# A change to a kernel

A Trainium2 kernel in raw Bass. Each change is traced through the code before it is run; then its result is given, and at the end why.

## The inputs

From the reference program:

~~~python
D_MODEL = 1024
BATCH = 1
SEQ = 256
DEPTH = 1
D_MIX = D_MODEL
GLA_HEADS = 4
GLA_HEAD_V = (D_MIX // 2) // GLA_HEADS
GLA_HEAD_K = GLA_HEAD_V // 2
GLA_GATE_RANK = 16
GLA_GATE_TAU = 16.0
GLA_CHUNK = 64
MOBA_HEADS = 4
MOBA_HEAD_DIM = (D_MIX - GLA_HEADS * GLA_HEAD_V) // MOBA_HEADS
MOBA_BLOCK = 256
MOBA_TOPK = 3
MOBA_QUERY_GROUP = 8
ROPE_THETA = 10000.0
D_FF = -(-8 * D_MODEL // (3 * 256)) * 256
EPS = 1e-6
GLA_QK = GLA_HEADS * GLA_HEAD_K
GLA_V = GLA_HEADS * GLA_HEAD_V
MOBA_W = MOBA_HEADS * MOBA_HEAD_DIM
IN_SIZES = (GLA_QK, GLA_QK, GLA_V, GLA_V, GLA_GATE_RANK, MOBA_W, MOBA_W, MOBA_W)
IN_OFFSETS = tuple(int(o) for o in np.cumsum((0,) + IN_SIZES))
D_IN_PROJ = IN_OFFSETS[-1]
kernel_name = "hymba_gla_moba_hybrid_block"
_drawn_inputs = setup_inputs
def setup_inputs(seed: int = 0) -> dict:
    key = jax.random.key(seed)
    ks = jax.random.split(key, 16)
    f32 = jnp.float32
    nrm = lambda k, shape, fan: jax.random.normal(k, shape, f32) * (fan ** -0.5)
    gain = lambda k, shape: 1.0 + 0.02 * jax.random.normal(k, shape, f32)
    x = jax.random.normal(ks[0], (BATCH, SEQ, D_MODEL), f32)
    offsets = jax.random.randint(ks[1], (BATCH, 1), 0, 1024, dtype=jnp.int32)
    positions = (offsets + jnp.arange(SEQ, dtype=jnp.int32)[None, :]).astype(jnp.int32)
    return {
        "x": x,
        "positions": positions,
        "norm1_gain": gain(ks[2], (DEPTH, D_MODEL)),
        "w_in": nrm(ks[3], (DEPTH, D_MODEL, D_IN_PROJ), D_MODEL),
        "w_gate_up": nrm(ks[4], (DEPTH, GLA_GATE_RANK, GLA_QK), GLA_GATE_RANK),
        "b_gate": 0.1 * jax.random.normal(ks[5], (DEPTH, GLA_QK), f32),
        "gla_out_gain": gain(ks[6], (DEPTH, GLA_HEAD_V)),
        "moba_out_gain": gain(ks[7], (DEPTH, MOBA_HEAD_DIM)),
        "w_out": nrm(ks[8], (DEPTH, D_MIX, D_MODEL), D_MIX),
        "norm2_gain": gain(ks[9], (DEPTH, D_MODEL)),
        "w_ffn_gate": nrm(ks[10], (DEPTH, D_MODEL, D_FF), D_MODEL),
        "w_ffn_up": nrm(ks[11], (DEPTH, D_MODEL, D_FF), D_MODEL),
        "w_ffn_down": nrm(ks[12], (DEPTH, D_FF, D_MODEL), D_FF),
        "final_norm_gain": gain(ks[13], (D_MODEL,)),
    }
def setup_inputs(seed=0):
    import zlib
    import numpy as np
    out = dict(_drawn_inputs(seed))
    spreads = {}
    factors = {'b_gate': 3.565,
     'gla_out_gain': 7.518,
     'moba_out_gain': 4.533,
     'norm2_gain': 4.757,
     'final_norm_gain': 2.75}
    for name, (base, spread) in spreads.items():
        noise = np.random.default_rng([zlib.crc32(name.encode()), seed]).standard_normal(out[name].shape)
        drawn = base * np.exp(spread * noise) if base else spread * noise
        out[name] = __import__('jax').numpy.asarray(drawn.astype(out[name].dtype))
    for name, factor in factors.items():
        out[name] = (out[name] * factor).astype(out[name].dtype)
    return out
~~~

## The kernel

This version passes the check below. Parts that the changes do not touch are left out, as marked.

~~~python
from contextlib import ExitStack
import numpy as np
import concourse.bass as bass
from concourse import mybir
P = 128
SEQ, D = 256, 1024
T = SEQ // P
KC = D // P
HEADS = 4
DV = 128
DK = 64
PAIRS = HEADS // 2
CHUNK = 64
CHUNKS = SEQ // CHUNK
RANK = 16
TAU = 16.0
QK = HEADS * DK
W = HEADS * DV
HALF = DV // 2
D_FF = 2816
EPS = 1e-6
ROPE_THETA = 10000.0
GQK, GV, GR, LOW, MQ, MK, MV = np.cumsum([0, 2 * QK, W, W, RANK, W, W]).tolist()
BLOCKS = (GQK, MQ, MK, MV, GV, GR)
FF = 256
PHASES = D_FF // FF
UNIT = 2048
RAW, RING = 3, 6
IN_UNITS, OUT_UNITS = 2 * len(BLOCKS), 4
PHASE0 = IN_UNITS + OUT_UNITS
UNITS = PHASE0 + 3 * PHASES
LOOPED = (PHASES - 3) // 2
LOW_COPIES = [P, KC, P // (2 * RANK), RANK]
SCALE = float(DV) ** -0.5
GATE_UP_BANKS = ((0, 3), (2, 3))
X2T_BANKS = (0, 3, 1, 2)
MASKED = -3.0e38
PI_BELOW = float(np.nextafter(np.float32(np.pi), np.float32(0)))
MAGIC = 1.5 * 2.0 ** 23
NORM1_ROW, NORM2_ROW, GLA_ROW, MOBA_ROW, GAIN_ROWS = 0, KC, 2 * KC, 2 * KC + 1, 2 * KC + 2
TWO_PI_BITS, TWO_PI_SCALE = 0x6487ED5110B4611A62633145C, 96
# ... lines 42 to 45 left out
        part = rest // grain * grain
# ... lines 47 to 49 left out
def phase_unit(j):
    return PHASE0 + 3 * j - (1 if j else 0)
def fill(u):
    return u // RAW + (1 if u % RAW else 0)
def build_block(nc, x, positions, norm1_gain, w_in, w_gate_up, b_gate, gla_out_gain, moba_out_gain,
                w_out, norm2_gain, w_ffn_gate, w_ffn_up, w_ffn_down, final_norm_gain, inv_freq, out):
    f32, f32r, i32 = mybir.dt.float32, mybir.dt.float32r, mybir.dt.int32
    ALU = mybir.AluOpType
    ACT = mybir.ActivationFunctionType
    AX = mybir.AxisListType
    with ExitStack() as ctx:
        def sb(name, shape, dt=f32):
            return ctx.enter_context(nc.sbuf_tensor(name, [P, *shape], dt))
        def sem(name):
            return ctx.enter_context(nc.semaphore(name))
        acc = ctx.enter_context(nc.psum_tensor("acc", [P, 4, 512], f32))
        aux = ctx.enter_context(nc.psum_tensor("aux", [P, 4, 512], f32))
        raw = sb("raw", [RAW, UNIT])
        w_hi = sb("w_hi", [RING, UNIT], f32r)
        w_lo = sb("w_lo", [RING, UNIT], f32r)
        x_sb = sb("x_sb", [T, D])
        aT_hi = sb("aT_hi", [KC, SEQ], f32r)
        aT_lo = sb("aT_lo", [KC, SEQ], f32r)
        pT_hi = sb("pT_hi", [2, SEQ], f32r)
        pT_lo = sb("pT_lo", [2, SEQ], f32r)
        ident = sb("ident", [P])
# ... lines 76 to 82 left out
        minus_half = sb("minus_half", [2 * HEADS])
# ... lines 84 to 89 left out
        cos_t = sb("cos_t", [T, HALF])
        sin_t = sb("sin_t", [T, HALF])
        ss = sb("ss", [2, T])
        ss_f = sb("ss_f", [T, 2])
        ms = sb("ms", [3, T])
        rstd = sb("rstd", [3, T])
        ss_h = sb("ss_h", [2, 2 * HEADS])
# ... lines 97 to 114 left out
        reuse_f = sb("reuse_f", [2048])
# ... lines 116 to 121 left out
        gain_f = reuse_a[:, :]
# ... lines 123 to 132 left out
        out_sb = reuse_e[:, :].rearrange("p (t n) -> p t n", t=T)
# ... lines 134 to 140 left out
        probT = reuse_f[:, 0:1536].rearrange("p (b h q) -> p b h q", b=3, h=HEADS)
        silu_r = reuse_f[:, 0:1024].rearrange("p (t h v) -> p t h v", t=T, h=HEADS)
        ang, turns, turns_lo, sin_arg = (reuse_e[:, n * T * HALF:(n + 1) * T * HALF] for n in range(4))
        x_loaded = [sem(f"x_loaded_{t}") for t in range(T)]
        rows_loaded = sem("rows_loaded")
        norm1_loaded = sem("norm1_loaded")
        low_loaded = sem("low_loaded")
        bias_loaded = sem("bias_loaded")
        first_loaded = [sem(f"first_loaded_{n}") for n in range(2)]
        up_loaded = sem("up_loaded")
        pos_loaded = sem("pos_loaded")
        gain_f_loaded = sem("gain_f_loaded")
        raw_loaded = [sem(f"raw_loaded_{s}") for s in range(RAW)]
        out_stored = sem("out_stored")
        consts_built = sem("consts_built")
        ident_built = sem("ident_built")
# ... lines 157 to 161 left out
        xT_in_psum = sem("xT_in_psum")
        xT_hi_ready = sem("xT_hi_ready")
        xT_lo_ready = sem("xT_lo_ready")
        first_hi_ready = sem("first_hi_ready")
        first_lo_ready = sem("first_lo_ready")
# ... lines 167 to 169 left out
        hi_ready = sem("hi_ready")
        lo_ready = sem("lo_ready")
        unit_used = sem("unit_used")
        ss_ready = sem("ss_ready")
        rstd_ready = sem("rstd_ready")
# ... lines 175 to 178 left out
        tile0_in_psum = sem("tile0_in_psum")
# ... lines 180 to 225 left out
        down_in_psum = sem("down_in_psum")
        x3_ready = sem("x3_ready")
        x3_sums_ready = sem("x3_sums_ready")
        gained = sem("gained")
        out_left_ready = sem("out_left_ready")
        out_right_ready = sem("out_right_ready")
        block = ctx.enter_context(nc.Block())
        @block.sync
        def _(sp):
            for t in range(T):
                sp.dma_start(x_sb[:, t, :], x[0, t * P:(t + 1) * P, :]).then_inc(x_loaded[t], 16)
            def load_unit(slot, parts):
                for dst, src in parts:
                    sp.dma_start(dst, src).then_inc(raw_loaded[slot], 16)
            def rows_unit(slot, w, row, n_rows, col, width):
                buf = raw[:, slot, :].rearrange("p (k n) -> p k n", k=n_rows)
# ... lines 242 to 250 left out
            def down_unit(slot, j):
                buf = raw[:, slot, :].rearrange("p (k n) -> p k n", k=2)
                load_unit(slot, [(buf[:, k, :], w_ffn_down[0, bass.ds(j * FF + k * P, P), :]) for k in range(2)])
            def raw_free(u):
                if isinstance(u, int) and u == RAW:
                    sp.wait_ge(first_lo_ready, 4)
                else:
                    sp.wait_ge(lo_ready, u - RAW)
            buf = raw[:, 0, :].rearrange("p (k n) -> p k n", k=4)
            for h in range(2):
                sp.dma_start(buf[:, 2 * h:2 * h + 2, :], w_in[0, 2 * h * P:2 * (h + 1) * P, BLOCKS[0]:BLOCKS[0] + 512]
                             .rearrange("(k p) n -> p k n", p=P)).then_inc(first_loaded[h], 16)
            sp.dma_start(low_raw[:, :, :], w_in[0, :, LOW:LOW + RANK].rearrange("(k p) n -> p k n", p=P)).then_inc(low_loaded, 16)
            for u in range(1, RAW):
                rows_unit(u, w_in[0], (u % 2) * 4 * P, 4, BLOCKS[u // 2], 512)
            for row, n_rows, src in ((NORM2_ROW, KC, norm2_gain.rearrange("l (k p) -> (l k) p", p=P)),
                                     (GLA_ROW, 1, gla_out_gain), (MOBA_ROW, 1, moba_out_gain)):
                sp.dma_start(other_rows[row - KC:row - KC + n_rows, :], src).then_inc(rows_loaded, 16)
            for n in range(2):
                sp.dma_start(w_up[n * RANK:(n + 1) * RANK, :], w_gate_up[0]).then_inc(up_loaded, 16)
# ... lines 271 to 293 left out
            raw_free(UNITS - 1)
            down_unit((UNITS - 1) % RAW, PHASES - 1)
            for t in range(T):
                halves = ((out_left_ready, slice(0, 512)), (out_right_ready, slice(512, D)))
                for ready, cols in (halves if t else halves[::-1]):
                    sp.wait_ge(ready, t + 1)
                    sp.dma_start(out[0, t * P:(t + 1) * P, cols], out_sb[:, t, cols]).then_inc(out_stored, 16)
            sp.wait_ge(out_stored, 16 * 2 * T)
        @block.gpsimd
        def _(pool):
            n_seq = [0]
            def then(ins):
                n_seq[0] += 1
                ins.then_inc(pool_seq, 1)
                pool.wait_ge(pool_seq, n_seq[0])
            with nc.allow_non_contiguous_dma(reason="256 positions, one per partition and tile"):
                pool.dma_start(pos_i[:, :], positions.rearrange("b (t p) -> p (b t)", p=P)).then_inc(pos_loaded, 16)
            pool.dma_start(freq[:, :], inv_freq.to_broadcast([P, HALF])).then_inc(pos_loaded, 16)
            then(nc.gpsimd.memset(ident[:, :], 0.0))
            nc.gpsimd.affine_select(out=ident[:, :], in_=ident[:, :], compare_op=ALU.not_equal, fill=1.0, base=0,
                                    pattern=[[-1, P]], channel_multiplier=1).then_inc(ident_built, 1)
            nc.gpsimd.memset(half_pi[:, :], float(np.pi / 2))
            nc.gpsimd.memset(one[:, :], 1.0)
            nc.gpsimd.memset(qdT[:, :, :, :], 0.0)
# ... lines 318 to 337 left out
            def wide_rstd(norm, t):
                pool.wait_ge(ss_ready, norm * T + t + 1)
                then(nc.gpsimd.tensor_scalar(ms[:, norm, t:t + 1], ss[:, norm, t:t + 1], 1.0 / D, EPS, ALU.mult, ALU.add))
                nc.gpsimd.tensor_tensor(rstd[:, norm, t:t + 1], ms[:, norm, t:t + 1], minus_half[:, 0:1],
                                        ALU.pow).then_inc(rstd_ready, 1)
# ... lines 343 to 349 left out
            for group in range(2):
                pool.wait_ge(ms_h_ready, group + 1)
                nc.gpsimd.tensor_tensor(rstd_h[:, group, :], ms_h[:, group, :], minus_half[:, :],
                                        ALU.pow).then_inc(rstd_h_ready, 1)
            for t in range(T):
                wide_rstd(1, t)
            for t in range(T):
                pool.wait_ge(x3_sums_ready, 2 * t + 1)
                then(nc.gpsimd.tensor_scalar(ms[:, 2, t:t + 1], ss_f[:, t, 0:1], 1.0 / D, EPS, ALU.mult, ALU.add))
                pool.wait_ge(x3_sums_ready, 2 * t + 2)
                then(nc.gpsimd.tensor_scalar(ss_f[:, t, 1:2], ss_f[:, t, 1:2], 1.0 / D, ms[:, 2, t:t + 1], ALU.mult, ALU.add))
                nc.gpsimd.tensor_tensor(rstd[:, 2, t:t + 1], ss_f[:, t, 1:2], minus_half[:, 0:1],
                                        ALU.pow).then_inc(rstd_ready, 1)
        @block.tensor
        def _(pe):
            def product(dst, k, t, right_hi, right_lo, first, last, left_hi=aT_hi, left_lo=aT_lo):
                tok = slice(t * P, (t + 1) * P)
                nc.tensor.matmul(dst, left_hi[:, k, tok], right_hi, start=first, stop=False)
                nc.tensor.matmul(dst, left_hi[:, k, tok], right_lo, start=False, stop=False)
                return nc.tensor.matmul(dst, left_lo[:, k, tok], right_hi, start=False, stop=last)
            def unit_ready(u):
                pe.wait_ge(hi_ready, u)
                pe.wait_ge(lo_ready, u)
            def weights(slot, width, k, lo=0, hi=None):
                hi = width if hi is None else hi
                return (w_hi[:, slot, k * width + lo:k * width + hi], w_lo[:, slot, k * width + lo:k * width + hi])
            pe.wait_ge(ident_built, 1)
            pe.wait_ge(norm1_loaded, 16)
            nc.tensor.transpose(acc[:, 3, NORM1_ROW:NORM1_ROW + KC], gain_rows[0:KC, :],
                                ident[0:KC, 0:KC]).then_inc(gains_in_psum, 1)
            def warm_up(n):
                for _ in range(n):
                    nc.tensor.transpose(acc[:, 2, 0:P], ident[:, :], ident[:, :])
            warm_up(4)
            for t in range(T):
                pe.wait_ge(x_loaded[t], 16)
                for bank in range(4):
                    for k in (2 * bank, 2 * bank + 1):
                        last = nc.tensor.transpose(aux[:, bank, (k % 2) * SEQ + t * P:(k % 2) * SEQ + (t + 1) * P],
                                                   x_sb[:, t, k * P:(k + 1) * P], ident[:, :])
                    if t == T - 1:
                        last.then_inc(xT_in_psum, 1)
            warm_up(8)
            def first_unit():
                for k in range(4):
                    pe.wait_ge(xT_hi_ready, k + 1)
                    pe.wait_ge(xT_lo_ready, k + 1)
                    pe.wait_ge(first_hi_ready, k + 1)
                    pe.wait_ge(first_lo_ready, k + 1)
                    for t in range(T):
                        last = product(acc[:, t, :], k, t, *weights(0, 512, k), k == 0, False)
                last.then_inc(unit_used, 1)
            def other_gains():
                pe.wait_ge(gains_ready, 1)
                pe.wait_ge(rows_loaded, 48)
                nc.tensor.transpose(acc[:, 3, 0:GAIN_ROWS - KC], other_rows[0:GAIN_ROWS - KC, :],
                                    ident[0:GAIN_ROWS - KC, 0:GAIN_ROWS - KC]).then_inc(gains_in_psum, 1)
# ... lines 407 to 416 left out
            def in_unit(u, midway=()):
                b, h = u // 2, u % 2
                unit_ready(u)
                if b == 1 and h == 0:
                    pe.wait_ge(lowT_ready, 1)
                    pe.wait_ge(gains_ready, 2)
                if b >= 2 and h == 0:
                    pe.wait_ge(block_ready, 2 * (b - 1))
                for t in range(T):
                    for k in range(4):
                        last = product(acc[:, 2 * (b % 2) + t, :], 4 * h + k, t, *weights(u % RING, 512, k),
                                       h == 0 and k == 0, h == 1 and k == 3)
                    if h == 1 and t == 0:
                        last.then_inc(tile0_in_psum, 1)
                    if t == 0:
                        for step in midway:
                            step()
                last.then_inc(unit_used, 1)
            def transposes(bank, blocks):
                for n, src in enumerate(blocks):
                    last = nc.tensor.transpose(aux[:, bank, n * P:(n + 1) * P], src, ident[:, :])
                return last
# ... lines 439 to 461 left out
            def moba_transposed(which):
                pe.wait_ge(rotated, which + 1)
                if which == 1:
                    pe.wait_ge(mT_by_act, 1)
                    pe.wait_ge(mT_by_dve, 1)
                for n, bank in enumerate((3, 0)):
                    transposes(bank, [m_rot[:, which, t, h, :] for h in (2 * n, 2 * n + 1)
                                      for t in range(T)]).then_inc(mT_in_psum, 1)
# ... lines 470 to 567 left out
                    pe.wait_ge(hiddenT_lo_ready, j - 1)
                transposes(1, [hidden[:, t, k * P:(k + 1) * P] for k in range(2)
                               for t in range(T)]).then_inc(hiddenT_in_psum, 1)
            def down(slot, j, tiles=range(T), first=False, last=False):
                pe.wait_ge(hiddenT_hi_ready, j)
                pe.wait_ge(hiddenT_lo_ready, j)
                hi, lo = (aT_hi, aT_lo) if last else (pT_hi, pT_lo)
                for t in tiles:
                    for n in range(2):
                        for k in range(2):
                            ins = product(acc[:, 2 * t + n, :], k, t, *weights(slot, D, k, 512 * n, 512 * n + 512),
                                          first and k == 0, last and k == 1, hi, lo)
                        if last:
                            ins.then_inc(down_in_psum, 1)
                if not last and tiles[-1] == T - 1:
                    ins.then_inc(unit_used, 1)
            def gate_up_phase(j, u, slot, parity):
                unit_ready(u)
                gate_up(slot % RING, 0, 0, parity)
                hidden_transposed(j)
                gate_up(slot % RING, 0, 1, parity)
                unit_ready(u + 1)
                for t in range(T):
                    gate_up((slot + 1) % RING, 1, t, parity)
            def ffn_phase(j, u, slot, parity, first=False):
                gate_up_phase(j, u, slot, parity)
                unit_ready(u + 2)
                down((slot + 2) % RING, j, first=first)
            midway = {3: [cumulate], 6: [lambda: moba_transposed(0)], 7: [lambda: moba_transposed(1)],
                      9: [probs_transposed], 10: [gla_updates], 11: [lambda: heads_transposed(0, (3, 0)), gla_outputs]}
            after = {0: [gate_low, other_gains], 1: [logits], 4: [gla_transposed], 6: [gla_scores],
                     7: [moba_scores], 9: [moba_outputs]}
            for u in range(IN_UNITS):
                if u == 0:
                    first_unit()
                else:
                    in_unit(u, midway.get(u, ()))
                for step in after.get(u, ()):
                    step()
            for t in range(T):
# ... lines 608 to 633 left out
                    ffn_phase(i * 2 + (2 + a), i * 6 + phase_unit(2 + a), phase_unit(2 + a), a)
            j, u = PHASES - 1, phase_unit(PHASES - 1)
            gate_up_phase(j, u, u, j % 2)
            unit_ready(u + 2)
            down((u + 2) % RING, j, tiles=(0,))
            hidden_transposed(PHASES)
            down((u + 2) % RING, j, tiles=(1,))
            unit_ready(UNITS - 1)
            down((UNITS - 1) % RING, PHASES, last=True)
        @block.scalar
        def _(act):
            n_seq = [0]
            def then(ins):
                n_seq[0] += 1
                ins.then_inc(act_seq, 1)
                act.wait_ge(act_seq, n_seq[0])
            act.dma_start(gain_rows[0:KC, :], norm1_gain.rearrange("l (k p) -> (l k) p", p=P)).then_inc(norm1_loaded, 16)
            nc.scalar.preload_act_table(ACT.Exp)
            def split_as(slot, fills, used=None):
                act.wait_ge(raw_loaded[slot % RAW], fills * 32)
                if used is not None:
                    act.wait_ge(unit_used, used)
                nc.scalar.copy(w_hi[:, slot % RING, :], raw[:, slot % RAW, :]).then_inc(hi_ready, 1)
            def split(u):
                split_as(u, fill(u), u - RING + 1 if u >= RING else None)
            def sum_squares(norm, t):
                nc.scalar.activation(reuse_f[:, t * D:(t + 1) * D], x_sb[:, t, :], ACT.Square,
                                     accum_out=ss[:, norm, t:t + 1]).then_inc(ss_ready, 1)
# ... lines 662 to 670 left out
            def take_xT(chunks):
                for k in chunks:
                    act.wait_ge(xT_in_psum, k // 2 + 1)
                    nc.scalar.mul(aT_hi[:, k, :], aux[:, k // 2, (k % 2) * SEQ:(k % 2 + 1) * SEQ],
                                  gains[:, NORM1_ROW + k:NORM1_ROW + k + 1]).then_inc(xT_hi_ready, 1)
            def split_first(half):
                act.wait_ge(first_loaded[half], 16)
                for k in (2 * half, 2 * half + 1):
                    nc.scalar.copy(w_hi[:, 0, k * 512:(k + 1) * 512], raw[:, 0, k * 512:(k + 1) * 512]).then_inc(first_hi_ready, 1)
            act.wait_ge(gains_ready, 1)
            take_xT((0, 1))
            split_first(0)
            take_xT((2, 3))
            split_first(1)
            take_xT((4, 5, 6, 7))
            act.wait_ge(low_loaded, 16)
            nc.scalar.copy(low_w[:, :, :, 0, :], low_raw[:, :, :].unsqueeze(2).to_broadcast(LOW_COPIES)).then_inc(low_hi_ready, 1)
            split(1)
            for t in range(T):
                act.wait_ge(x_loaded[t], 16)
                sum_squares(0, t)
            split(2)
            split(3)
            take_block(0, gqk)
            act.wait_ge(logits_ready, 1)
# ... lines 696 to 798 left out
            def take_hiddenT(dst):
                nc.scalar.copy(dst, aux[:, 1, :].rearrange("p (k s) -> p k s", k=2)).then_inc(hiddenT_hi_ready, 1)
            def ffn_phase(j, u, fills, slot, parity, n_units=3):
                act.wait_ge(hiddenT_in_psum, j)
                act.wait_ge(unit_used, u)
                take_hiddenT(pT_hi[:, :, :])
                for n in range(n_units):
                    split_as(slot + 3 + n, fills - (0 if (slot + n) % RAW else 1), u + (n + 4 - RING))
                take_gate(j, u, parity)
            ffn_phase(1, phase_unit(1), fill(phase_unit(2) + 1), phase_unit(1), 1)
            with act.Fori(0, LOOPED) as i:
# ... lines 810 to 812 left out
            ffn_phase(PHASES - 1, phase_unit(PHASES - 1), fill(phase_unit(PHASES) + 1), phase_unit(PHASES - 1),
                      (PHASES - 1) % 2, n_units=1)
            act.wait_ge(hiddenT_in_psum, PHASES)
            take_hiddenT(aT_hi[:, 0:2, :])
            def x3_squares(n):
                t, cols = n // 2, slice((n % 2) * 512, (n % 2 + 1) * 512)
                act.wait_ge(x3_ready, n + 1)
                nc.scalar.activation(reuse_f[:, n * 512:(n + 1) * 512], x_sb[:, t, cols], ACT.Square,
                                     accum_out=ss_f[:, t, n % 2:n % 2 + 1]).then_inc(x3_sums_ready, 1)
            def out_right(t):
                act.wait_ge(rstd_ready, 2 * T + t + 1)
                act.wait_ge(gained, 2 * t + 2)
                nc.scalar.mul(out_sb[:, t, 512:D], out_sb[:, t, 512:D], rstd[:, 2, t:t + 1]).then_inc(out_right_ready, 1)
            for n in range(3):
                x3_squares(n)
            out_right(0)
            x3_squares(3)
            out_right(1)
        @block.vector
        def _(dve):
            n_seq = [0]
            def then(ins):
                n_seq[0] += 1
                ins.then_inc(dve_seq, 1)
                dve.wait_ge(dve_seq, n_seq[0])
            def split(u, slot=None):
                slot = u if slot is None else slot
                dve.wait_ge(hi_ready, u)
                nc.vector.tensor_tensor(w_lo[:, slot % RING, :], raw[:, slot % RAW, :],
                                        w_hi[:, slot % RING, :].bitcast(f32), ALU.subtract).then_inc(lo_ready, 1)
            def lo_of_scaled(out_lo, src, gain, hi):
                return nc.vector.scalar_tensor_tensor(out=out_lo, in0=src, scalar=gain, in1=hi.bitcast(f32),
                                                      op0=ALU.mult, op1=ALU.subtract)
            def take_xT(chunks):
                for k in chunks:
                    dve.wait_ge(xT_hi_ready, k // 2 * 2 + 2)
                    lo_of_scaled(aT_lo[:, k, :], aux[:, k // 2, (k % 2) * SEQ:(k % 2 + 1) * SEQ],
                                 gains[:, NORM1_ROW + k:NORM1_ROW + k + 1], aT_hi[:, k, :]).then_inc(xT_lo_ready, 1)
            def split_first(k):
                dve.wait_ge(first_hi_ready, k + 1)
                cols = slice(k * 512, (k + 1) * 512)
                nc.vector.tensor_tensor(w_lo[:, 0, cols], raw[:, 0, cols], w_hi[:, 0, cols].bitcast(f32),
                                        ALU.subtract).then_inc(first_lo_ready, 1)
            dve.wait_ge(gains_in_psum, 1)
            nc.vector.tensor_copy(gains[:, 0:KC], acc[:, 3, 0:KC]).then_inc(gains_ready, 1)
            dve.wait_ge(gains_ready, 1)
            for k in range(4):
                take_xT((k,))
                split_first(k)
            take_xT((4, 5, 6, 7))
            split(1)
            dve.wait_ge(low_in_psum, 1)
            nc.vector.tensor_copy(lowT[0:2 * RANK, :], acc[0:2 * RANK, 2, 0:SEQ]).then_inc(lowT_ready, 1)
            dve.wait_ge(gains_in_psum, 2)
            nc.vector.tensor_copy(gains[:, KC:GAIN_ROWS], acc[:, 3, 0:GAIN_ROWS - KC]).then_inc(gains_ready, 1)
            split(2)
            split(3)
# ... lines 870 to 1008 left out
            def residual(t, n, ready):
                cols = slice(512 * n, 512 * n + 512)
                nc.vector.tensor_tensor(x_sb[:, t, cols], acc[:, 2 * t + n, :], x_sb[:, t, cols], ALU.add).then_inc(ready, 1)
# ... lines 1012 to 1035 left out
            def take_hiddenT(j, hi, lo):
                dve.wait_ge(hiddenT_hi_ready, j)
                nc.vector.tensor_tensor(lo, aux[:, 1, :].rearrange("p (k s) -> p k s", k=2), hi.bitcast(f32),
                                        ALU.subtract).then_inc(hiddenT_lo_ready, 1)
            def ffn_phase(j, u, slot, parity, n_units=3):
                take_hiddenT(j, pT_hi[:, :, :], pT_lo[:, :, :])
                for n in range(n_units):
                    split(u + 3 + n, slot + 3 + n)
                take_up(j, parity)
# ... lines 1045 to 1049 left out
            ffn_phase(PHASES - 1, phase_unit(PHASES - 1), phase_unit(PHASES - 1), (PHASES - 1) % 2, n_units=1)
            take_hiddenT(PHASES, aT_hi[:, 0:2, :], aT_lo[:, 0:2, :])
            def x3_part(n):
                dve.wait_ge(down_in_psum, n + 1)
                residual(n // 2, n % 2, x3_ready)
            def gain_part(n):
                t, cols = n // 2, slice((n % 2) * 512, (n % 2 + 1) * 512)
                dve.wait_ge(x3_ready, n + 1)
                nc.vector.tensor_tensor(out_sb[:, t, cols], x_sb[:, t, cols], gain_f[:, cols], ALU.mult).then_inc(gained, 1)
            def out_left(t):
                dve.wait_ge(rstd_ready, 2 * T + t + 1)
                dve.wait_ge(gained, 2 * t + 1)
                nc.vector.tensor_scalar(out_sb[:, t, 0:512], out_sb[:, t, 0:512], rstd[:, 2, t:t + 1], None,
                                        ALU.mult).then_inc(out_left_ready, 1)
            dve.wait_ge(gain_f_loaded, 16)
            for n in range(3):
                x3_part(n)
                gain_part(n)
            x3_part(3)
            out_left(0)
            gain_part(3)
            out_left(1)
_INS = ["x", "positions", "norm1_gain", "w_in", "w_gate_up", "b_gate", "gla_out_gain", "moba_out_gain", "w_out",
        "norm2_gain", "w_ffn_gate", "w_ffn_up", "w_ffn_down", "final_norm_gain"]
def kernel(**inputs):
# ... lines 1075 to 1081 left out
    args = [nc.dram_tensor(f"in_{name}", a.shape, _mybir.dt.from_np(a.dtype), kind="ExternalInput").ap()
            for name, a in arrays.items()]
    out = nc.dram_tensor("out", (1, SEQ, D), _mybir.dt.float32, kind="ExternalOutput").ap()
# ... lines 1085 to 1088 left out
~~~

## The check

Each version is built for the chip and then run in the instruction-level simulator with its race detector on. The run must end, and the outputs must be finite and agree with the reference within bounds. A version can fail by a data race, a semaphore race, a deadlock, NaN or inf, wrong values, a read of memory that it has not written, or a refusal by the build. The simulator fills memory that was never written with NaN and refuses most reads of bytes that still belong to an earlier tile.

## Change 1, to the kernel above

~~~diff
--- before.py
+++ after.py
@@ -27,6 +27,8 @@
 UNIT = 2048
 RAW, RING = 3, 6
 IN_UNITS, OUT_UNITS = 2 * len(BLOCKS), 4
+EARLY = 2
+X_PARTS = 4
 PHASE0 = IN_UNITS + OUT_UNITS
 UNITS = PHASE0 + 3 * PHASES
 LOOPED = (PHASES - 3) // 2
@@ -34,6 +36,8 @@
 SCALE = float(DV) ** -0.5
 GATE_UP_BANKS = ((0, 3), (2, 3))
 X2T_BANKS = (0, 3, 1, 2)
+X3_PARTS = ((0, 0, 512), (0, 512, 1024), (1, 0, 512), (1, 512, 768), (1, 768, 1024))
+SHARE = (512, 576)
 MASKED = -3.0e38
 PI_BELOW = float(np.nextafter(np.float32(np.pi), np.float32(0)))
 MAGIC = 1.5 * 2.0 ** 23
@@ -50,7 +54,7 @@
 def phase_unit(j):
     return PHASE0 + 3 * j - (1 if j else 0)
 def fill(u):
-    return u // RAW + (1 if u % RAW else 0)
+    return u // RAW + (1 if u % RAW >= EARLY else 0)
 def build_block(nc, x, positions, norm1_gain, w_in, w_gate_up, b_gate, gla_out_gain, moba_out_gain,
                 w_out, norm2_gain, w_ffn_gate, w_ffn_up, w_ffn_down, final_norm_gain, inv_freq, out):
     f32, f32r, i32 = mybir.dt.float32, mybir.dt.float32r, mybir.dt.int32
@@ -90,7 +94,8 @@
         cos_t = sb("cos_t", [T, HALF])
         sin_t = sb("sin_t", [T, HALF])
         ss = sb("ss", [2, T])
-        ss_f = sb("ss_f", [T, 2])
+        ss_f = sb("ss_f", [len(X3_PARTS)])
+        ms_f = sb("ms_f", [len(X3_PARTS)])
         ms = sb("ms", [3, T])
         rstd = sb("rstd", [3, T])
         ss_h = sb("ss_h", [2, 2 * HEADS])
@@ -141,12 +146,12 @@
         probT = reuse_f[:, 0:1536].rearrange("p (b h q) -> p b h q", b=3, h=HEADS)
         silu_r = reuse_f[:, 0:1024].rearrange("p (t h v) -> p t h v", t=T, h=HEADS)
         ang, turns, turns_lo, sin_arg = (reuse_e[:, n * T * HALF:(n + 1) * T * HALF] for n in range(4))
-        x_loaded = [sem(f"x_loaded_{t}") for t in range(T)]
+        x_loaded = [sem(f"x_loaded_{p}") for p in range(X_PARTS)]
         rows_loaded = sem("rows_loaded")
         norm1_loaded = sem("norm1_loaded")
         low_loaded = sem("low_loaded")
         bias_loaded = sem("bias_loaded")
-        first_loaded = [sem(f"first_loaded_{n}") for n in range(2)]
+        first_loaded = [sem(f"first_loaded_{n}") for n in range(4 * EARLY)]
         up_loaded = sem("up_loaded")
         pos_loaded = sem("pos_loaded")
         gain_f_loaded = sem("gain_f_loaded")
@@ -232,8 +237,20 @@
         block = ctx.enter_context(nc.Block())
         @block.sync
         def _(sp):
-            for t in range(T):
-                sp.dma_start(x_sb[:, t, :], x[0, t * P:(t + 1) * P, :]).then_inc(x_loaded[t], 16)
+            def x_part(p):
+                cols = slice(p * 2 * P, (p + 1) * 2 * P)
+                sp.dma_start(x_sb[:, :, cols], x[0, :, cols].rearrange("(t p) n -> p t n", p=P)).then_inc(x_loaded[p], 16)
+            def first_part(n):
+                sp.dma_start(raw[:, n // 4, (n % 4) * 512:(n % 4 + 1) * 512],
+                             w_in[0, n * P:(n + 1) * P, BLOCKS[0]:BLOCKS[0] + 512]).then_inc(first_loaded[n], 16)
+            x_part(0)
+            for n in range(2):
+                first_part(n)
+            x_part(1)
+            for n in range(2, 4):
+                first_part(n)
+            x_part(2)
+            x_part(3)
             def load_unit(slot, parts):
                 for dst, src in parts:
                     sp.dma_start(dst, src).then_inc(raw_loaded[slot], 16)
@@ -252,16 +269,14 @@
                 buf = raw[:, slot, :].rearrange("p (k n) -> p k n", k=2)
                 load_unit(slot, [(buf[:, k, :], w_ffn_down[0, bass.ds(j * FF + k * P, P), :]) for k in range(2)])
             def raw_free(u):
-                if isinstance(u, int) and u == RAW:
-                    sp.wait_ge(first_lo_ready, 4)
+                if isinstance(u, int) and u < RAW + EARLY:
+                    sp.wait_ge(first_lo_ready, 4 * (u - RAW + 1))
                 else:
-                    sp.wait_ge(lo_ready, u - RAW)
-            buf = raw[:, 0, :].rearrange("p (k n) -> p k n", k=4)
-            for h in range(2):
-                sp.dma_start(buf[:, 2 * h:2 * h + 2, :], w_in[0, 2 * h * P:2 * (h + 1) * P, BLOCKS[0]:BLOCKS[0] + 512]
-                             .rearrange("(k p) n -> p k n", p=P)).then_inc(first_loaded[h], 16)
+                    sp.wait_ge(lo_ready, u - RAW - EARLY + 1)
+            for n in range(4, 4 * EARLY):
+                first_part(n)
             sp.dma_start(low_raw[:, :, :], w_in[0, :, LOW:LOW + RANK].rearrange("(k p) n -> p k n", p=P)).then_inc(low_loaded, 16)
-            for u in range(1, RAW):
+            for u in range(EARLY, RAW):
                 rows_unit(u, w_in[0], (u % 2) * 4 * P, 4, BLOCKS[u // 2], 512)
             for row, n_rows, src in ((NORM2_ROW, KC, norm2_gain.rearrange("l (k p) -> (l k) p", p=P)),
                                      (GLA_ROW, 1, gla_out_gain), (MOBA_ROW, 1, moba_out_gain)):
@@ -294,10 +309,8 @@
             raw_free(UNITS - 1)
             down_unit((UNITS - 1) % RAW, PHASES - 1)
             for t in range(T):
-                halves = ((out_left_ready, slice(0, 512)), (out_right_ready, slice(512, D)))
-                for ready, cols in (halves if t else halves[::-1]):
-                    sp.wait_ge(ready, t + 1)
-                    sp.dma_start(out[0, t * P:(t + 1) * P, cols], out_sb[:, t, cols]).then_inc(out_stored, 16)
+                sp.wait_ge(out_left_ready, t + 1)
+                sp.dma_start(out[0, t * P:(t + 1) * P, 0:SHARE[t]], out_sb[:, t, 0:SHARE[t]]).then_inc(out_stored, 16)
             sp.wait_ge(out_stored, 16 * 2 * T)
         @block.gpsimd
         def _(pool):
@@ -306,12 +319,12 @@
                 n_seq[0] += 1
                 ins.then_inc(pool_seq, 1)
                 pool.wait_ge(pool_seq, n_seq[0])
+            then(nc.gpsimd.memset(ident[:, :], 0.0))
+            nc.gpsimd.affine_select(out=ident[:, :], in_=ident[:, :], compare_op=ALU.not_equal, fill=1.0, base=0,
+                                    pattern=[[-1, P]], channel_multiplier=1).then_inc(ident_built, 1)
             with nc.allow_non_contiguous_dma(reason="256 positions, one per partition and tile"):
                 pool.dma_start(pos_i[:, :], positions.rearrange("b (t p) -> p (b t)", p=P)).then_inc(pos_loaded, 16)
             pool.dma_start(freq[:, :], inv_freq.to_broadcast([P, HALF])).then_inc(pos_loaded, 16)
-            then(nc.gpsimd.memset(ident[:, :], 0.0))
-            nc.gpsimd.affine_select(out=ident[:, :], in_=ident[:, :], compare_op=ALU.not_equal, fill=1.0, base=0,
-                                    pattern=[[-1, P]], channel_multiplier=1).then_inc(ident_built, 1)
             nc.gpsimd.memset(half_pi[:, :], float(np.pi / 2))
             nc.gpsimd.memset(one[:, :], 1.0)
             nc.gpsimd.memset(qdT[:, :, :, :], 0.0)
@@ -353,13 +366,13 @@
                                         ALU.pow).then_inc(rstd_h_ready, 1)
             for t in range(T):
                 wide_rstd(1, t)
-            for t in range(T):
-                pool.wait_ge(x3_sums_ready, 2 * t + 1)
-                then(nc.gpsimd.tensor_scalar(ms[:, 2, t:t + 1], ss_f[:, t, 0:1], 1.0 / D, EPS, ALU.mult, ALU.add))
-                pool.wait_ge(x3_sums_ready, 2 * t + 2)
-                then(nc.gpsimd.tensor_scalar(ss_f[:, t, 1:2], ss_f[:, t, 1:2], 1.0 / D, ms[:, 2, t:t + 1], ALU.mult, ALU.add))
-                nc.gpsimd.tensor_tensor(rstd[:, 2, t:t + 1], ss_f[:, t, 1:2], minus_half[:, 0:1],
-                                        ALU.pow).then_inc(rstd_ready, 1)
+            for n, (t, lo, hi) in enumerate(X3_PARTS):
+                pool.wait_ge(x3_sums_ready, n + 1)
+                then(nc.gpsimd.tensor_scalar(ms_f[:, n:n + 1], ss_f[:, n:n + 1], 1.0 / D,
+                                             ms_f[:, n - 1:n] if lo else EPS, ALU.mult, ALU.add))
+                if hi == D:
+                    nc.gpsimd.tensor_tensor(rstd[:, 2, t:t + 1], ms_f[:, n:n + 1], minus_half[:, 0:1],
+                                            ALU.pow).then_inc(rstd_ready, 1)
         @block.tensor
         def _(pe):
             def product(dst, k, t, right_hi, right_lo, first, last, left_hi=aT_hi, left_lo=aT_lo):
@@ -368,8 +381,8 @@
                 nc.tensor.matmul(dst, left_hi[:, k, tok], right_lo, start=False, stop=False)
                 return nc.tensor.matmul(dst, left_lo[:, k, tok], right_hi, start=False, stop=last)
             def unit_ready(u):
-                pe.wait_ge(hi_ready, u)
-                pe.wait_ge(lo_ready, u)
+                pe.wait_ge(hi_ready, u - EARLY + 1)
+                pe.wait_ge(lo_ready, u - EARLY + 1)
             def weights(slot, width, k, lo=0, hi=None):
                 hi = width if hi is None else hi
                 return (w_hi[:, slot, k * width + lo:k * width + hi], w_lo[:, slot, k * width + lo:k * width + hi])
@@ -380,25 +393,25 @@
             def warm_up(n):
                 for _ in range(n):
                     nc.tensor.transpose(acc[:, 2, 0:P], ident[:, :], ident[:, :])
-            warm_up(4)
-            for t in range(T):
-                pe.wait_ge(x_loaded[t], 16)
-                for bank in range(4):
-                    for k in (2 * bank, 2 * bank + 1):
-                        last = nc.tensor.transpose(aux[:, bank, (k % 2) * SEQ + t * P:(k % 2) * SEQ + (t + 1) * P],
+            warm_up(10)
+            def x_transposed(part):
+                pe.wait_ge(x_loaded[part], 16)
+                for k in (2 * part, 2 * part + 1):
+                    for t in range(T):
+                        last = nc.tensor.transpose(aux[:, part, (k % 2) * SEQ + t * P:(k % 2) * SEQ + (t + 1) * P],
                                                    x_sb[:, t, k * P:(k + 1) * P], ident[:, :])
-                    if t == T - 1:
-                        last.then_inc(xT_in_psum, 1)
-            warm_up(8)
-            def first_unit():
-                for k in range(4):
-                    pe.wait_ge(xT_hi_ready, k + 1)
-                    pe.wait_ge(xT_lo_ready, k + 1)
-                    pe.wait_ge(first_hi_ready, k + 1)
-                    pe.wait_ge(first_lo_ready, k + 1)
-                    for t in range(T):
-                        last = product(acc[:, t, :], k, t, *weights(0, 512, k), k == 0, False)
-                last.then_inc(unit_used, 1)
+                last.then_inc(xT_in_psum, 1)
+            def first_rows(k):
+                pe.wait_ge(xT_hi_ready, k + 1)
+                pe.wait_ge(xT_lo_ready, k + 1)
+                pe.wait_ge(first_hi_ready, k + 1)
+                pe.wait_ge(first_lo_ready, k + 1)
+                for t in range(T):
+                    last = product(acc[:, t, :], k, t, *weights(k // 4, 512, k % 4), k == 0, k == KC - 1)
+                    if k == KC - 1 and t == 0:
+                        last.then_inc(tile0_in_psum, 1)
+                if k % 4 == 3:
+                    last.then_inc(unit_used, 1)
             def other_gains():
                 pe.wait_ge(gains_ready, 1)
                 pe.wait_ge(rows_loaded, 48)
@@ -568,19 +581,22 @@
                     pe.wait_ge(hiddenT_lo_ready, j - 1)
                 transposes(1, [hidden[:, t, k * P:(k + 1) * P] for k in range(2)
                                for t in range(T)]).then_inc(hiddenT_in_psum, 1)
-            def down(slot, j, tiles=range(T), first=False, last=False):
+            def down_part(slot, t, lo_col, hi_col, first=False, last=False):
+                left = (aT_hi, aT_lo) if last else (pT_hi, pT_lo)
+                n = lo_col // 512
+                for k in range(2):
+                    ins = product(acc[:, 2 * t + n, lo_col - 512 * n:hi_col - 512 * n], k, t,
+                                  *weights(slot, D, k, lo_col, hi_col), first and k == 0, last and k == 1 and hi_col % 512 == 0, *left)
+                return ins
+            def hiddenT_ready(j):
                 pe.wait_ge(hiddenT_hi_ready, j)
                 pe.wait_ge(hiddenT_lo_ready, j)
-                hi, lo = (aT_hi, aT_lo) if last else (pT_hi, pT_lo)
-                for t in tiles:
+            def down(slot, j, first=False):
+                hiddenT_ready(j)
+                for t in range(T):
                     for n in range(2):
-                        for k in range(2):
-                            ins = product(acc[:, 2 * t + n, :], k, t, *weights(slot, D, k, 512 * n, 512 * n + 512),
-                                          first and k == 0, last and k == 1, hi, lo)
-                        if last:
-                            ins.then_inc(down_in_psum, 1)
-                if not last and tiles[-1] == T - 1:
-                    ins.then_inc(unit_used, 1)
+                        last = down_part(slot, t, 512 * n, 512 * n + 512, first)
+                last.then_inc(unit_used, 1)
             def gate_up_phase(j, u, slot, parity):
                 unit_ready(u)
                 gate_up(slot % RING, 0, 0, parity)
@@ -595,13 +611,24 @@
                 down((slot + 2) % RING, j, first=first)
             midway = {3: [cumulate], 6: [lambda: moba_transposed(0)], 7: [lambda: moba_transposed(1)],
                       9: [probs_transposed], 10: [gla_updates], 11: [lambda: heads_transposed(0, (3, 0)), gla_outputs]}
-            after = {0: [gate_low, other_gains], 1: [logits], 4: [gla_transposed], 6: [gla_scores],
-                     7: [moba_scores], 9: [moba_outputs]}
-            for u in range(IN_UNITS):
-                if u == 0:
-                    first_unit()
-                else:
-                    in_unit(u, midway.get(u, ()))
+            after = {4: [gla_transposed], 6: [gla_scores], 7: [moba_scores], 9: [moba_outputs]}
+            x_transposed(0)
+            warm_up(6)
+            first_rows(0)
+            x_transposed(1)
+            first_rows(1)
+            first_rows(2)
+            x_transposed(2)
+            x_transposed(3)
+            for k in range(3, 6):
+                first_rows(k)
+            gate_low()
+            other_gains()
+            for k in range(6, KC):
+                first_rows(k)
+            logits()
+            for u in range(EARLY, IN_UNITS):
+                in_unit(u, midway.get(u, ()))
                 for step in after.get(u, ()):
                     step()
             for t in range(T):
@@ -634,12 +661,21 @@
                     ffn_phase(i * 2 + (2 + a), i * 6 + phase_unit(2 + a), phase_unit(2 + a), a)
             j, u = PHASES - 1, phase_unit(PHASES - 1)
             gate_up_phase(j, u, u, j % 2)
+            before, final = (u + 2) % RING, (UNITS - 1) % RING
             unit_ready(u + 2)
-            down((u + 2) % RING, j, tiles=(0,))
+            hiddenT_ready(j)
+            for n in range(2):
+                down_part(before, 0, 512 * n, 512 * n + 512)
             hidden_transposed(PHASES)
-            down((u + 2) % RING, j, tiles=(1,))
+            down_part(before, 1, 0, 512)
+            down_part(before, 1, 512, 768)
             unit_ready(UNITS - 1)
-            down((UNITS - 1) % RING, PHASES, last=True)
+            hiddenT_ready(PHASES)
+            for t, lo, hi in X3_PARTS[:3]:
+                down_part(final, t, lo, hi, last=True).then_inc(down_in_psum, 1)
+            down_part(before, 1, 768, D)
+            for t, lo, hi in X3_PARTS[3:]:
+                down_part(final, t, lo, hi, last=True).then_inc(down_in_psum, 1)
         @block.scalar
         def _(act):
             n_seq = [0]
@@ -673,23 +709,28 @@
                     act.wait_ge(xT_in_psum, k // 2 + 1)
                     nc.scalar.mul(aT_hi[:, k, :], aux[:, k // 2, (k % 2) * SEQ:(k % 2 + 1) * SEQ],
                                   gains[:, NORM1_ROW + k:NORM1_ROW + k + 1]).then_inc(xT_hi_ready, 1)
-            def split_first(half):
-                act.wait_ge(first_loaded[half], 16)
-                for k in (2 * half, 2 * half + 1):
-                    nc.scalar.copy(w_hi[:, 0, k * 512:(k + 1) * 512], raw[:, 0, k * 512:(k + 1) * 512]).then_inc(first_hi_ready, 1)
+            def split_first(n):
+                act.wait_ge(first_loaded[n], 16)
+                cols = slice((n % 4) * 512, (n % 4 + 1) * 512)
+                nc.scalar.copy(w_hi[:, n // 4, cols], raw[:, n // 4, cols]).then_inc(first_hi_ready, 1)
             act.wait_ge(gains_ready, 1)
             take_xT((0, 1))
             split_first(0)
+            split_first(1)
             take_xT((2, 3))
-            split_first(1)
-            take_xT((4, 5, 6, 7))
+            split_first(2)
+            split_first(3)
+            take_xT((4, 5))
+            split_first(4)
+            take_xT((6, 7))
+            split_first(5)
             act.wait_ge(low_loaded, 16)
             nc.scalar.copy(low_w[:, :, :, 0, :], low_raw[:, :, :].unsqueeze(2).to_broadcast(LOW_COPIES)).then_inc(low_hi_ready, 1)
-            split(1)
+            split_first(6)
+            split_first(7)
+            split(2)
             for t in range(T):
-                act.wait_ge(x_loaded[t], 16)
                 sum_squares(0, t)
-            split(2)
             split(3)
             take_block(0, gqk)
             act.wait_ge(logits_ready, 1)
@@ -803,7 +844,7 @@
                 act.wait_ge(unit_used, u)
                 take_hiddenT(pT_hi[:, :, :])
                 for n in range(n_units):
-                    split_as(slot + 3 + n, fills - (0 if (slot + n) % RAW else 1), u + (n + 4 - RING))
+                    split_as(slot + 3 + n, fills + (1 if (slot + n) % RAW >= EARLY else 0), u + (n + 4 - RING))
                 take_gate(j, u, parity)
             ffn_phase(1, phase_unit(1), fill(phase_unit(2) + 1), phase_unit(1), 1)
             with act.Fori(0, LOOPED) as i:
@@ -815,19 +856,22 @@
             act.wait_ge(hiddenT_in_psum, PHASES)
             take_hiddenT(aT_hi[:, 0:2, :])
             def x3_squares(n):
-                t, cols = n // 2, slice((n % 2) * 512, (n % 2 + 1) * 512)
+                t, lo, hi = X3_PARTS[n]
                 act.wait_ge(x3_ready, n + 1)
-                nc.scalar.activation(reuse_f[:, n * 512:(n + 1) * 512], x_sb[:, t, cols], ACT.Square,
-                                     accum_out=ss_f[:, t, n % 2:n % 2 + 1]).then_inc(x3_sums_ready, 1)
-            def out_right(t):
+                nc.scalar.activation(reuse_f[:, t * D + lo:t * D + hi], x_sb[:, t, lo:hi], ACT.Square,
+                                     accum_out=ss_f[:, n:n + 1]).then_inc(x3_sums_ready, 1)
+            def out_right(t, n_gained):
                 act.wait_ge(rstd_ready, 2 * T + t + 1)
-                act.wait_ge(gained, 2 * t + 2)
-                nc.scalar.mul(out_sb[:, t, 512:D], out_sb[:, t, 512:D], rstd[:, 2, t:t + 1]).then_inc(out_right_ready, 1)
+                act.wait_ge(gained, n_gained)
+                nc.scalar.mul(out_sb[:, t, SHARE[t]:D], out_sb[:, t, SHARE[t]:D], rstd[:, 2, t:t + 1]).then_inc(out_right_ready, 1)
+                act.wait_ge(out_right_ready, t + 1)
+                act.dma_start(out[0, t * P:(t + 1) * P, SHARE[t]:D], out_sb[:, t, SHARE[t]:D]).then_inc(out_stored, 16)
             for n in range(3):
                 x3_squares(n)
-            out_right(0)
+            out_right(0, 2)
             x3_squares(3)
-            out_right(1)
+            x3_squares(4)
+            out_right(1, 5)
         @block.vector
         def _(dve):
             n_seq = [0]
@@ -837,7 +881,7 @@
                 dve.wait_ge(dve_seq, n_seq[0])
             def split(u, slot=None):
                 slot = u if slot is None else slot
-                dve.wait_ge(hi_ready, u)
+                dve.wait_ge(hi_ready, u - EARLY + 1)
                 nc.vector.tensor_tensor(w_lo[:, slot % RING, :], raw[:, slot % RAW, :],
                                         w_hi[:, slot % RING, :].bitcast(f32), ALU.subtract).then_inc(lo_ready, 1)
             def lo_of_scaled(out_lo, src, gain, hi):
@@ -848,10 +892,10 @@
                     dve.wait_ge(xT_hi_ready, k // 2 * 2 + 2)
                     lo_of_scaled(aT_lo[:, k, :], aux[:, k // 2, (k % 2) * SEQ:(k % 2 + 1) * SEQ],
                                  gains[:, NORM1_ROW + k:NORM1_ROW + k + 1], aT_hi[:, k, :]).then_inc(xT_lo_ready, 1)
-            def split_first(k):
-                dve.wait_ge(first_hi_ready, k + 1)
-                cols = slice(k * 512, (k + 1) * 512)
-                nc.vector.tensor_tensor(w_lo[:, 0, cols], raw[:, 0, cols], w_hi[:, 0, cols].bitcast(f32),
+            def split_first(n):
+                dve.wait_ge(first_hi_ready, n + 1)
+                slot, cols = n // 4, slice((n % 4) * 512, (n % 4 + 1) * 512)
+                nc.vector.tensor_tensor(w_lo[:, slot, cols], raw[:, slot, cols], w_hi[:, slot, cols].bitcast(f32),
                                         ALU.subtract).then_inc(first_lo_ready, 1)
             dve.wait_ge(gains_in_psum, 1)
             nc.vector.tensor_copy(gains[:, 0:KC], acc[:, 3, 0:KC]).then_inc(gains_ready, 1)
@@ -859,8 +903,11 @@
             for k in range(4):
                 take_xT((k,))
                 split_first(k)
-            take_xT((4, 5, 6, 7))
-            split(1)
+            take_xT((4, 5))
+            split_first(4)
+            take_xT((6, 7))
+            for n in range(5, 4 * EARLY):
+                split_first(n)
             dve.wait_ge(low_in_psum, 1)
             nc.vector.tensor_copy(lowT[0:2 * RANK, :], acc[0:2 * RANK, 2, 0:SEQ]).then_inc(lowT_ready, 1)
             dve.wait_ge(gains_in_psum, 2)
@@ -1050,25 +1097,29 @@
             ffn_phase(PHASES - 1, phase_unit(PHASES - 1), phase_unit(PHASES - 1), (PHASES - 1) % 2, n_units=1)
             take_hiddenT(PHASES, aT_hi[:, 0:2, :], aT_lo[:, 0:2, :])
             def x3_part(n):
+                t, lo, hi = X3_PARTS[n]
+                bank = 2 * t + lo // 512
                 dve.wait_ge(down_in_psum, n + 1)
-                residual(n // 2, n % 2, x3_ready)
+                nc.vector.tensor_tensor(x_sb[:, t, lo:hi], acc[:, bank, lo - lo // 512 * 512:hi - lo // 512 * 512],
+                                        x_sb[:, t, lo:hi], ALU.add).then_inc(x3_ready, 1)
             def gain_part(n):
-                t, cols = n // 2, slice((n % 2) * 512, (n % 2 + 1) * 512)
+                t, lo, hi = X3_PARTS[n]
                 dve.wait_ge(x3_ready, n + 1)
-                nc.vector.tensor_tensor(out_sb[:, t, cols], x_sb[:, t, cols], gain_f[:, cols], ALU.mult).then_inc(gained, 1)
-            def out_left(t):
+                nc.vector.tensor_tensor(out_sb[:, t, lo:hi], x_sb[:, t, lo:hi], gain_f[:, lo:hi], ALU.mult).then_inc(gained, 1)
+            def out_left(t, n_gained):
                 dve.wait_ge(rstd_ready, 2 * T + t + 1)
-                dve.wait_ge(gained, 2 * t + 1)
-                nc.vector.tensor_scalar(out_sb[:, t, 0:512], out_sb[:, t, 0:512], rstd[:, 2, t:t + 1], None,
+                dve.wait_ge(gained, n_gained)
+                nc.vector.tensor_scalar(out_sb[:, t, 0:SHARE[t]], out_sb[:, t, 0:SHARE[t]], rstd[:, 2, t:t + 1], None,
                                         ALU.mult).then_inc(out_left_ready, 1)
             dve.wait_ge(gain_f_loaded, 16)
             for n in range(3):
                 x3_part(n)
                 gain_part(n)
-            x3_part(3)
-            out_left(0)
-            gain_part(3)
-            out_left(1)
+            out_left(0, 2)
+            for n in range(3, 5):
+                x3_part(n)
+                gain_part(n)
+            out_left(1, 5)
 _INS = ["x", "positions", "norm1_gain", "w_in", "w_gate_up", "b_gate", "gla_out_gain", "moba_out_gain", "w_out",
         "norm2_gain", "w_ffn_gate", "w_ffn_up", "w_ffn_down", "final_norm_gain"]
 def kernel(**inputs):
~~~

### Trace

1. Hunks in order.
- Constants `EARLY = 2`, `X_PARTS = 4`, `X3_PARTS` (five parts; the last two are columns 512:768 and 768:1024 of tile 1), `SHARE = (512, 576)`.
- `fill(u)` adds 1 only when `u % RAW >= EARLY`.
- `ss_f` and the new `ms_f` become [P, 5].
- `x_loaded` has 4 semaphores, `first_loaded` has 8.
- Sync: x loads in 4 column parts; units 0 and 1 load in 8 pieces; `raw_free` counts shift; only the left stores remain.
- Pool: `ident` is built before the DMAs; the final rstd runs over five parts.
- PE: `unit_ready` shifts; new `x_transposed`, `first_rows`, `down_part`, `hiddenT_ready`; new opening order; new tail on `acc` banks 0 to 3 with five `down_in_psum` increments.
- ACT: `split_first(n)`; `split(1)` and the `x_loaded` wait removed; `fills` formula in `ffn_phase`; tail with its own store DMA.
- DVE: `split` wait shifts; `split_first(n)`; `x3_part` reads column ranges of `acc`.

2. `raw_loaded` counts. Slot 0 now receives counted loads for units 3, 6, ...; slot 1 for 4, 7, ...; slot 2 for 2, 5, .... The new `fill` gives fill(2)=1, fill(3)=1, fill(4)=1, fill(5)=2, fill(6)=2, fill(48)=16. Each equals the count of loads on that slot up to the unit.

3. `fills` in ACT `ffn_phase`. `phase_unit(1)` = 18 and `phase_unit(2) + 1` = 22. The old fill(22) was 8; the new is 7. For j=1 the units split are 21, 22, 23, which need 7, 7, 8. The formula adds 1 when `(18 + n) % 3 >= 2`, giving 7, 7, 8. For the last call, `phase_unit(10)` = 45, fill(49) = 16, unit 48 needs 16, and n=0 adds 0. Both printed calls agree. The call inside `act.Fori` is left out, so its `fills` argument cannot be checked.

4. `hi_ready` and `lo_ready`. Unit 2 now gives the first increment, so unit u gives count u−1, which is `u - EARLY + 1` in `unit_ready` and in DVE `split`. `raw_free(3)` waits `first_lo_ready >= 4` and `raw_free(4)` waits for 8, which are the DVE reads of raw slots 0 and 1, each behind the ACT read through `first_hi_ready`. `raw_free(5)` waits `lo_ready >= 1`, the split of unit 2; `raw_free(48)` waits for 44, the split of unit 45. The slots are freed by the right reader.

5. `unit_used` and `tile0_in_psum`. `first_rows(3)` and `first_rows(7)` increment `unit_used` to 1 and 2, replacing `first_unit` and `in_unit(1)`. `first_rows(7)` at t=0 gives the `tile0_in_psum` increment that unit 1 gave. In the tail the old `down(..., tiles=(1,))` incremented `unit_used` once more for unit 47; the new tail does not. The largest printed waits are `act.wait_ge(unit_used, u)` with u=45 and `u + (n + 4 - RING)` = 43, and the printed waits do not need the dropped increment; `take_gate` is left out.

6. Opening order, asked as a cycle of waits. PE `first_rows(0)` needs `xT_lo_ready >= 1`; DVE `take_xT((0,))` waits `xT_hi_ready >= 2`, which ACT gives after `xT_in_psum >= 1` from `x_transposed(0)`. `first_rows(2)` needs bank 1, and `x_transposed(1)` stands before it. `first_rows(3..5)` follow `x_transposed(2)` and `(3)`. `first_rows(5)` needs `first_lo_ready >= 6`; DVE reaches `split_first(5)` after `take_xT((6, 7))`, which needs `xT_hi_ready >= 8`, supplied by ACT once bank 3 is filled. `first_rows(6)` needs `split_first(6)` on both engines, and DVE issues it before `dve.wait_ge(low_in_psum, 1)`. `other_gains` waits on `rows_loaded`, issued by sync before any `raw_free`. No cycle appears in the printed lines. `gate_low` and `logits` are left out.

7. `aux` banks at the start. Each `x_transposed(part)` writes only bank `part` and increments after its last transpose; ACT reads after that, and DVE reads after both ACT reads of the bank by `k // 2 * 2 + 2`. One engine at a time touches each bank. The removed `x_loaded` wait before `sum_squares(0, t)` is covered by `act.wait_ge(xT_in_psum, 4)` in `take_xT((6, 7))`, since PE passed all four `x_loaded` waits before that increment.

8. Accumulation in the tail. Every `down_part` there has `first=False`, so each adds onto the open group. Bank 3 receives `before` on 0:256, then `before` on 256:512, then `final` on 0:256 and on 256:512. Each column gets both contributions once. `stop` is set only when `hi_col % 512 == 0`; the Trainium skill, "PSUM — Partial Sum Buffer", states that the last flag has no observable effect on hardware and that a synchronised read in mid-group is allowed. The arithmetic is complete.

9. Bank use in the tail. `down_in_psum` takes values 1, 2, 3 for banks 0, 1, 2. `x3_part(2)` reads bank 2 while PE writes bank 3, which are different banks. Then part 3, `(1, 512, 768)`, writes `acc[:, 3, 0:256]` and increments to 4. Part 4, `(1, 768, 1024)`, follows directly with six matmuls into `acc[:, 3, 256:512]` and no wait in front. DVE `x3_part(3)` has `bank = 2 * 1 + 1 = 3`, waits only `dve.wait_ge(down_in_psum, n + 1)` = 4, and reads `acc[:, 3, 0:256]` on all 128 partitions. Is that read ordered against the matmuls of part 4? PE has no wait on `x3_ready`. DVE's earlier waits are `rstd_ready >= 5` and `gained >= 2` in `out_left(0, 2)`; these trace back through Pool, ACT and DVE to `down_in_psum >= 2`, and `x3_part(2)` reaches 3. None reaches 5. The Trainium skill, "PSUM — Partial Sum Buffer", states that two engines on one bank and quadrant collide even at disjoint columns, and that guards go by bank, not by address. The old code gave each of the four parts a whole bank. The VectorE read and the TensorE writes of bank 3 are unordered here, whatever the timing.

10. Remaining tail counts. `x3_ready`, `x3_sums_ready` and `gained` each reach 5. Pool chains `ms_f[n-1]` into `ms_f[n]` behind `then`, starting from `EPS` when `lo` is 0 (n=0 and n=2), and writes rstd at n=1 and n=4, giving `rstd_ready` 5 and 6. `ms_f` is written before every read. `out_left(1, 5)` covers 0:576 and `out_right(1, 5)` covers 576:1024, both after `gained >= 5`. ACT waits `out_right_ready` before its DMA. `out_stored` gets two sync and two ACT DMAs, 64 in all, matching `16 * 2 * T`. A PSUM and an SBUF input in one `tensor_tensor` is one PSUM input, which is legal.

11. Weighing. The counts of steps 2 to 7 and 10 close on printed lines, with the loop call and `gate_low` unseen. The fault of step 9 is missing synchronisation that holds on every schedule: `x3_part(3)` reads bank 3 of `acc` with nothing ordering it against part 4's matmuls into the same bank. A complaint about reading a group without its stop flag is possible but rests on no stated rule. The forecast is a failure by a PSUM bank conflict, reported as a data race.

Verdict before the run: it fails with a data race (chance of passing: 12 in 100).

### Result

The version failed with a data race.

~~~text
PsumBankConflict: PSUM bank conflict (core 0): DVE READ(acc) and the earlier PE WRITE(acc) both use PSUM bank 3, partitions 0-31, and nothing orders them: the earlier instruction is PE instruction #1416 and engine DVE is only synchronized with PE instructions through #1410.
Prior Instruction I-1473 :  PE Matmult out=[dt.float32@acc_set+1792:[[2048, 128], [1, 256]]] in=[dt.float32r@w_hi_set+1792:[[12288, 128], [1, 256]], dt.float32r@aT_lo_set+384:[[2048, 128], [1, 128]]] start_tensor_calc=False stop_tensor_calc=True tile_size=(128, 128) tile_position=(0, 0)  update:S[down_in_psum]++1
Current Instruction I-2200 : DVE TensorTensor wait:S[down_in_psum]>=4 out=[dt.float32@x_sb_set+1536:[[2048, 128], [1, 256]]] in=[dt.float32@acc_set+1536:[[2048, 128], [1, 256]], dt.float32@x_sb_set+1536:[[2048, 128], [1, 256]]] op=AluOpType.add  update:S[x3_ready]++1
~~~

## Trying a fix

Step 9 found it. PE #1411 to #1416 are part 4's six matmuls at `acc_set+1792`; `down_in_psum` = 4 covers only #1410, yet DVE reads `acc_set+1536` in the same bank 3. The read has to wait for count 5.

~~~diff
--- before.py
+++ after.py
@@ -1100,5 +1100,5 @@
                 t, lo, hi = X3_PARTS[n]
                 bank = 2 * t + lo // 512
-                dve.wait_ge(down_in_psum, n + 1)
+                dve.wait_ge(down_in_psum, n + (1 if hi % 512 == 0 else 2))
                 nc.vector.tensor_tensor(x_sb[:, t, lo:hi], acc[:, bank, lo - lo // 512 * 512:hi - lo // 512 * 512],
                                         x_sb[:, t, lo:hi], ALU.add).then_inc(x3_ready, 1)
~~~

The five waits become 1, 2, 3, 5, 5, so both reads of bank 3 follow every matmul into it, including the one with the stop flag. PE never waits on `x3_ready` in the printed tail, and it supplies five increments, so no cycle of waits arises. The other parts each end their own bank. What remains is a second fault that the first hid, most likely in the loop call or other left-out lines. Chance of passing: 85 in 100.

The patched version passed the check.

The run confirms that the bank's last matmul now precedes both reads; the patched version was not run on a chip. The patch cures the fault and keeps all five parts. It gives up the add of part 3 beside part 4's matmuls, an overlap that bank 3 cannot allow. For the order alone, PE could instead wait for `x3_ready` to reach 4 before part 4, but the read would then come before the matmul that sets the stop flag, and no run tested that.

## Why change 1 failed

The rule comes from the Trainium skill, "PSUM — Partial Sum Buffer": two engines on one bank and quadrant collide even at disjoint columns. By that page a run on the chip goes wrong where the accesses overlap in time: `PSUM_COLLISION` is raised and the reader mostly gets wrong data. In the original kernel each `down_in_psum` increment closed a whole bank.

The trace in hindsight. Step 9 decided it, naming the same bank and wait value as the message. Step 11's doubt about reading a group without its stop flag is not settled: the failing run reported the bank conflict, and in the patched version part 4's last matmul, which sets the flag, comes before the read. Step 3 left the `act.Fori` call open, step 5 left `take_gate` open, and step 6 left `gate_low` and `logits` open. The patched version differs only in one wait of the tail, so those counts hold in the simulator, including the dropped `unit_used` increment. The trace named no second fault, and the passing run showed none.

To carry over. When a change splits a PSUM result into column parts narrower than a bank, each with its own semaphore increment, compute each part's bank and check every matmul into that bank on the quadrants read, not only those into the columns read. Each must be ordered against the read: either the reader's wait covers it, or PE waits for the read before issuing it.
